# A change to a kernel

A Trainium2 kernel in raw Bass. Each change is traced through the code before it is run; then its result is given, and at the end why.

## The inputs

From the reference program:

~~~python
D_MODEL = 1024
BATCH = 1
SEQ = 128
DEPTH = 2
DEC_BATCH = 1
DEC_SEQ = 128
PAST_LEN = 128
GRID_W = 64
N_BRANCH = 4
BR_W = D_MODEL // N_BRANCH
MLA_HEADS = 4
MLA_NOPE = 64
MLA_ROPE = 32
MLA_QK = MLA_NOPE + MLA_ROPE
MLA_V = BR_W // MLA_HEADS
MLA_Q_LORA = 256
MLA_KV_LORA = 128
SC_W = BR_W
SC_K = 3
NA_HEADS = 4
NA_HD = BR_W // NA_HEADS
NA_W = NA_HEADS * NA_HD
NA_WIN_R = 8
NA_WIN_C = 16
CF_W = BR_W
CF_K = 31
D_FF = 3584
N_EXPERTS = 8
TOP_K = 2
D_FF_E = 3584
N_DENSE = (DEPTH + 1) // 2
N_MOE = DEPTH // 2
ROPE_THETA = 10000.0
EPS = 1e-6
Q_BLOCK = 128
DENSE_SWEEP_KEYS = 2048
_S1 = MLA_Q_LORA
_S2 = _S1 + MLA_KV_LORA + MLA_ROPE
_S3 = _S2 + 3 * SC_W
_S4 = _S3 + 3 * NA_W
_S5 = _S4 + 2 * CF_W
IN_COLS = _S5 + N_BRANCH * D_MODEL
IN_SPLITS = (_S1, _S2, _S3, _S4, _S5)
kernel_name = 'hybrid_diffusion_mla_natten_conv_step'
~~~

The reference program's inputs, by name, type and shape:

~~~text
x_prompt: float32 [1, 128, 1024]
x_sample: float32 [1, 128, 1024]
cache_mla_ckv: float32 [1, 2, 128, 128]
cache_mla_kpe: float32 [1, 2, 128, 32]
cache_na_k: float32 [1, 2, 128, 4, 64]
cache_na_v: float32 [1, 2, 128, 4, 64]
c: float32 [1, 1024]
c_ctx: float32 [1024]
w_ada: float32 [2, 1024, 6144]
b_ada: float32 [2, 6144]
g_norm1: float32 [2, 1024]
w_in: float32 [2, 1024, 6560]
g_qa: float32 [2, 256]
w_uq: float32 [2, 256, 384]
g_kva: float32 [2, 128]
w_ukv: float32 [2, 128, 512]
g_mla_q: float32 [2, 96]
g_mla_k: float32 [2, 96]
sc_w: float32 [2, 3, 256]
g_na_q: float32 [2, 64]
g_na_k: float32 [2, 64]
na_rpb: float32 [2, 4, 15, 31]
cf_w: float32 [2, 31, 256]
cf_b: float32 [2, 256]
cf_ln_g: float32 [2, 256]
cf_ln_b: float32 [2, 256]
w_br: float32 [2, 4, 256, 1024]
w_o: float32 [2, 1024, 1024]
g_norm2: float32 [2, 1024]
w_ff_gate: float32 [1, 1024, 3584]
w_ff_up: float32 [1, 1024, 3584]
w_ff_down: float32 [1, 3584, 1024]
w_router: float32 [1, 1024, 8]
w_e_gate: float32 [1, 8, 1024, 3584]
w_e_up: float32 [1, 8, 1024, 3584]
w_e_down: float32 [1, 8, 3584, 1024]
~~~

## The kernel

This version passes the check below. Parts that the changes do not touch are left out, as marked.

~~~python
import concourse.bass as bass
from concourse import mybir
from contextlib import ExitStack
F32 = mybir.dt.float32
F32R = mybir.dt.float32r
I32 = mybir.dt.int32
ALU = mybir.AluOpType
ACT = mybir.ActivationFunctionType
AX = mybir.AxisListType
P = 128
D = 1024
KT = D // P
TOK = 128
NT = 2 * TOK
DEPTH = 2
GRID_W = 64
# ... lines 17 to 24 left out
NEXP = 8
STRIP = 32
# ... lines 27 to 48 left out
RAW = 3
HALF = 2048
# ... lines 51 to 56 stand in the diff
K_COS, K_SIN = 640, 656
K_KEPT = 672
# ... lines 59 to 61 left out
M_TOK, M_SC, M_CF, M_GATE, M_BR, M_O, M_HALVES = 0, 5, 8, 10, 26, 30, 34
def ffn_order():
    order = []
    for c in range(CHUNKS):
        order += [("gate", c), ("up", c)]
        if c:
            order.append(("down", c - 1))
    order.append(("down", CHUNKS - 1))
# ... lines 70 to 75 left out
STEPS = 2 * PAIRS + 1
E_LOADS = [(_kind, _q) for _q in range(2) for _kind in ("up", "gate")]
for _q in range(2, STEPS):
    E_LOADS += [("up", _q), ("gate", _q), ("down", _q - 2)]
E_LOADS += [("down", STEPS - 2), ("down", STEPS - 1)]
# ... lines 81 to 87 left out
B_GATE, B_UP, B_TURN, B_Y, B_SIDE, B_LAST = 0, 1, 2, 3, 5, 7
B_LATE, B_LATE_UP = B_SIDE, B_SIDE + 1
UP_PARTS = (B_GATE, B_UP, B_LATE)
Y_PARTS = (B_Y, B_Y + 1, B_LAST)
# ... lines 92 to 101 stand in the diff
                               ("down", 2), ("gate", 5), ("down", 3), ("gate", 6)]):
    ADA_FF[2 * FFN.index((_k, _c))] = [(1, _n)]
ADA_MIX1 = [(1, 10), (1, 11)]
ADA_BANK = (7, 4, 5, 6, 7, 7, 4, 7, 4, 7, 4, 5) \
# ... lines 106 to 112 stand in the diff
def plan_slots():
    slots = []
    for l in range(DEPTH):
        h = 0
        for kind, i, n in MIXER:
            for k in range(h, h + n):
                slots += [("ada", a, c, 0) for a, c in ada_before("mix", l, k)]
            slots.append((kind, l, i, n))
            h += n
        if l == 0:
            for j, (kind, c) in enumerate(FFN):
                for k in (2 * j, 2 * j + 1):
                    slots += [("ada", a, b, 0) for a, b in ada_before("ff", 0, k)]
                slots.append((kind, 0, c, 2))
    return slots
SLOTS = plan_slots()
SLOT_OF = []
# ... lines 130 to 132 left out
ADA_UNIT = []
MIX, FF = [[], []], []
for _s, (_kind, _l, _i, _n) in enumerate(SLOTS):
    FIRST_HALF.append(len(SLOT_OF))
    if _kind == "ada":
        ADA_SLOT.append(_s)
        ADA_UNIT.append((_l, _i))
    for _h in range(_n):
        _phase, _halves = ("ff", FF) if _kind in ("gate", "up", "down") else ("mix", MIX[_l])
        ROLE.append((_phase, _l, len(_halves)))
        _halves.append(len(SLOT_OF))
        SLOT_OF.append((_s, _h))
HALVES = len(SLOT_OF)
def units_before(H):
    return [ADA_UNIT.index(u) for u in ada_before(*ROLE[H])] if 0 <= H < HALVES else []
def ada_bank(a):
    return ADA_BANK[a]
def merged_at(h):
    first = 2 * (h - M_BR) - 2
    return range(max(first, 0), KT if h == M_O - 1 else first + 2)
# ... lines 153 to 155 left out
def build(nc, x_prompt, x_sample, cache_mla_ckv, cache_mla_kpe, cache_na_k, cache_na_v, c, c_ctx,
          w_ada, b_ada, g_norm1, w_in, g_qa, w_uq, g_kva, w_ukv, g_mla_q, g_mla_k, sc_w,
# ... lines 158 to 160 left out
    with ExitStack() as ctx:
        def sb(name, shape, dt=F32):
            return ctx.enter_context(nc.sbuf_tensor(name, shape, dt))
        def sem(name):
            return ctx.enter_context(nc.semaphore(name))
        raw = sb("raw", [P, RAW, 2 * HALF])
# ... lines 167 to 174 left out
        scaleT = sb("scaleT", [P, 2, KT, 2])
# ... lines 176 to 178 left out
        with ExitStack() as dense:
            whi = dense.enter_context(nc.sbuf_tensor("whi", [P, PIECES, PIECE], F32R))
            wlo = dense.enter_context(nc.sbuf_tensor("wlo", [P, PIECES, PIECE], F32R))
            acts_hi = dense.enter_context(nc.sbuf_tensor("acts_hi", [P, 2 * HALF], F32R))
            acts_lo = dense.enter_context(nc.sbuf_tensor("acts_lo", [P, 2 * HALF], F32R))
            xT = dense.enter_context(nc.sbuf_tensor("xT", [P, KT, NT], F32))
            KV = dense.enter_context(nc.sbuf_tensor("KV", [P, 3, 512], F32))
            tokN = dense.enter_context(nc.sbuf_tensor("tokN", [P, 2, 768], F32))
# ... lines 187 to 193 left out
            cond32 = dense.enter_context(nc.sbuf_tensor("cond32", [P, KT, 32], F32))
# ... lines 195 to 201 left out
        e_raw = sb("e_raw", [P, E_SLOTS - RAW, 2 * HALF])
# ... lines 203 to 206 left out
        e_slot = [raw[:, (len(SLOTS) + n) % RAW, :] for n in range(RAW)] \
            + [e_raw[:, n, :] for n in range(E_SLOTS - RAW)]
        ident = consts[:, K_ID:K_ID + P]
        sq = big[:, 0:2048].rearrange("p (k t) -> p k t", k=KT)
        hF = big[:, 2048:4096].rearrange("p (k t) -> p k t", k=KT)
# ... lines 212 to 215 left out
        cf = big[:, 7168:8192].rearrange("p (b t) -> p b t", b=4)
# ... lines 217 to 229 left out
        brow = tokN[0:48, 0, 0:128]
# ... lines 231 to 239 left out
        xe = KTf[:, 0:KT * P].rearrange("p (k s) -> p k s", k=KT)
# ... lines 241 to 252 left out
        wr = qk[:, 0:64].rearrange("p (k e) -> p k e", k=KT)
# ... lines 254 to 269 left out
        pairs = qk[:, 410:474].rearrange("p (a e) -> p a e", a=NEXP)
        before = big[:, 2048:2048 + 64 * LEVELS * LEVELS].rearrange("p (a e) -> p a e", a=8 * LEVELS)
# ... lines 272 to 274 left out
        gate2 = [gate2_b[:, n, :] for n in range(2)]
        vals = qk[:, 740:740 + 6 * NEXP].rearrange("p (q t e) -> p q t e", q=3, t=2)
# ... lines 277 to 282 stand in the diff
         ada_used, v_turned, v_kept, x_turned, x_kept, ada_kept, ada_turned, mod_kept,
         sq_done, stat_done, ms_done, sd_done, hF_done, h_hi, h_lo, drained, xv_read,
         proj_read, pair_sum, merged_f, merged_hi, merged_lo, wo_read) = map(sem, (
# ... lines 286 to 290 left out
        (stats_in, squared, qa_normed, na_ready, hank_in, bias_turned, bias_kept, latent_turned, latent_kept,
# ... lines 292 to 294 left out
         stored) = map(sem, (
# ... lines 296 to 300 left out
        (ff_sum, selg_done, counted, step_done, ff_act_done, ff_hid_done, ff_hi, ff_lo, ff_read, lg_done, h2_turned, h2_kept,
         mask_done, pos_done, tab_done, staged, sel_done, selT_t, selT_kept, xe_t, xe_kept,
         gate_done, up_done, part_done, up_parted, up_sum, e_hid, e_turn, e_kept, down_done, y_parted, y_first, y_kept, sc_fill,
         res_turned, res_kept, sc_gated, pair_exp, item_added, out_ready, y_stored) = map(sem, (
# ... lines 305 to 308 left out
        def cols(w, l, a, n):
            return w[l, :, a:a + n].rearrange("(k p) n -> p k n", p=P)
# ... lines 311 to 320 stand in the diff
                return (8, 256 if i else 512), cols(w_in, l, C_SC + 512 * i, 256 if i else 512)
            if kind == "cf":
                return (8, 512), cols(w_in, l, C_CF, 512)
            if kind == "gates":
                return (8, 512), cols(w_in, l, C_GATE + 512 * i, 512)
            if kind == "branch":
                return (8, 512), w_br[l].rearrange("n (k p) d -> p (n k) d", p=P)[:, :, 512 * i:512 * i + 512]
            if kind == "out":
                return (8, 512), cols(w_o, l, 512 * i, 512)
            if kind == "gate":
                return (8, 512), cols(w_ff_gate, 0, 512 * i, 512)
# ... lines 332 to 349 stand in the diff
        def e_load(kind, ch, i):
            j = E_LOADS.index((kind, ch))
# ... lines 352 to 358 stand in the diff
            return (1, 2, 5, 6)[m]
        def ff_used(kind, ch):
# ... lines 361 to 363 left out
        def _(sp):
            sp.dma_start(consts[:, :], shape_consts[:, 0:K_KEPT]).then_inc(consts_in, 16)
# ... lines 366 to 376 stand in the diff
                    sp.dma_start(xtok[:, 0, :], x_prompt[0]).then_inc(x_in, 16)
                    sp.dma_start(xtok[:, 1, :], x_sample[0]).then_inc(x_in, 16)
            def given_back(j, i):
                kind, ch = E_LOADS[j]
                if kind == "down":
                    sp.wait_ge(down_done, i * CHUNKS + (ch + 1))
                elif ch % 2 == 0 and ch < STEPS - 1:
                    sp.wait_ge(step_done, i * PAIRS + (ch // 2 + 1))
                else:
                    sp.wait_ge(gate_done, i * CHUNKS + (ch + 1))
                    sp.wait_ge(up_done, i * CHUNKS + (ch + 1))
            def item_loads(e, i):
                for j, (kind, ch) in enumerate(E_LOADS):
                    if kind == "down":
                        src = w_e_down[0, bass.ds(e, 1), 512 * ch:512 * ch + 512, :]\
                            .rearrange("a (p k) n -> p (a k) n", p=P)
                    else:
                        w = w_e_gate if kind == "gate" else w_e_up
                        src = w[0, bass.ds(e, 1), :, 512 * ch:512 * ch + 512] if ch == STEPS - 1 else \
                            w[0, bass.ds(e, 1), :, 1024 * (ch // 2):1024 * (ch // 2) + 1024]
                        src = src.rearrange("a (p k) n -> p (a k) n", p=P)
                        if ch < STEPS - 1:
                            src = src[:, 4 * (ch % 2):4 * (ch % 2) + 4, :]
                    if not isinstance(i, int):
                        given_back((j - LOOP_SLOTS) % LOADS, i if j >= LOOP_SLOTS else i - 1)
                    elif LOADS * i + j >= E_SLOTS:
                        prior = LOADS * i + j - E_SLOTS
                        given_back(prior % LOADS, prior // LOADS)
                    elif j < RAW:
                        s = len(SLOTS) - RAW + j
                        sp.wait_ge(lo_piece, 2 * (FIRST_HALF[s] + SLOTS[s][3]))
                    elif j == RAW:
                        sp.wait_ge(piece_used, 2 * HALVES)
                    elif j == RAW + 4:
                        sp.wait_ge(stored, 64 * DEPTH)
                        sp.wait_ge(res_turned, 4)
                        sp.wait_ge(hF_done, 16)
                    sp.dma_start(e_load(kind, ch, i)[1], src)\
                        .then_inc(e_landed[e_place(j, i)], 16)
            item_loads(0, 0)
            sp.wait_ge(tab_done, 1)
            n_items = sp.value_load(itab[0:1, 0:1], min_val=NEXP, max_val=ITEMS)
            for i in range(1, FIXED):
                item_loads(sp.value_load(itab[0:1, i + 1:i + 2], min_val=0, max_val=NEXP - 1), i)
            with sp.Fori(FIXED, n_items) as i:
                e = sp.value_load(itab[0:1, bass.ds(i + 1, 1)], min_val=0, max_val=NEXP - 1)
                item_loads(e, i)
            for r in range(4):
                half = slice(512 * (r // 2), 512 * (r // 2) + 512)
                sp.wait_ge(out_ready, r + 1)
                sp.dma_start((y_prompt, y_sample)[r % 2][0, :, half], acc[:, r % 2, half]).then_inc(y_stored, 16)
            sp.wait_ge(y_stored, 64)
            sp.wait_ge(stored, 64 * DEPTH)
        @block.gpsimd
        def _(pool):
# ... lines 432 to 436 left out
            def load_vectors(l):
                for src, at, n in ((g_norm1[l], V_N1, 8), (g_norm2[l], V_N2, 8), (g_qa[l], V_QA, 2),
                                   (cf_b[l], V_CFB, 2), (cf_ln_g[l], V_LNG, 2), (cf_ln_b[l], V_LNB, 2)):
                    pool.dma_start(vrow[at:at + n, :], src.rearrange("(k p) -> k p", p=P)).then_inc(vrow_in, 16)
# ... lines 441 to 447 left out
            for l in range(DEPTH):
                if l:
                    pool.wait_ge(piece_used, 2 * (MIX[l - 1][-1] + 1))
                else:
                    pool.wait_ge(ada_used, ADA_FIRST)
                for dst, src in ((wuq[:, :, :], w_uq[l].rearrange("(k p) n -> p k n", p=P)),
# ... lines 454 to 459 left out
                    pool.dma_start(dst, src).then_inc(small_in, 16)
                pool.dma_start(ckc, cache_mla_ckv[0, l]).then_inc(cache_in, 16)
                pool.dma_start(kpc, cache_mla_kpe[0, l]).then_inc(cache_in, 16)
                for rq in range(2):
                    for rk in range(2):
                        src = bass.AP(na_rpb.tensor, l * 1860 + (rk - rq + 7) * 31 + 15 - (GRID_W - 1),
                                      [[1, GRID_W], [465, HEADS], [1, GRID_W]])
                        pool.dma_start(hank[rq * 64:rq * 64 + 64, :, rk * 64:rk * 64 + 64], src)\
# ... lines 468 to 488 left out
                pool.dma_start(new_na_k[0, l].rearrange("s h d -> s (h d)"), tokN[:, 0, 256:512])\
                    .then_inc(stored, 16)
                pool.dma_start(new_na_v[0, l].rearrange("s h d -> s (h d)"), tokN[:, 0, 512:768])\
# ... lines 492 to 495 left out
                for j in range(KT):
# ... lines 497 to 502 left out
            pool.wait_ge(piece_used, 2 * (MIX[-1][-1] + 1))
# ... lines 504 to 506 left out
        def _(act):
            def flat2(a):
                return a.rearrange("p a b -> p (a b)")
# ... lines 510 to 517 stand in the diff
                act.activation(h, part, ACT.Copy).then_inc(hi_piece, 1)
            act.wait_ge(cond_turned, 1)
            act.activation(small[:, 64:80], ps[:, 7, 0:16], ACT.Tanh, scale=0.5).then_inc(cond_th, 1)
# ... lines 521 to 523 left out
                    act.activation(flat2(xT[:, 2 * b:2 * b + 2, :]), ps[:, b, :], ACT.Copy).then_inc(x_kept, 1)
            def square(p):
                act.activation(sq[:, 2 * p:2 * p + 2, :], xT[:, 2 * p:2 * p + 2, :], ACT.Square).then_inc(sq_done, 1)
# ... lines 527 to 534 stand in the diff
            def keep_vectors(m):
                dst, n = (badaT[:, m // 2, :], 48) if m % 2 else (vecT[:, m // 2, :], V_ROWS)
                act.wait_ge(v_turned, m + 1)
                act.activation(dst, ps[:, vector_bank(m), 0:n], ACT.Copy).then_inc(v_kept, 1)
            def keep_ada(a):
                act.wait_ge(ada_used, a + 1)
                if a >= 2:
                    act.wait_ge(ada_turned, a - 1)
                act.activation(ada_row(a), ps[:, ada_bank(a), :], ACT.Copy).then_inc(ada_kept, 1)
            def evac(l, f, dst, func=ACT.Copy, n=512, scale=1.0):
                act.wait_ge(piece_used, filled(l, f))
                act.activation(dst, ps[:, f % 4, 0:n], func, scale=scale).then_inc(drained, 1)
            def squares(dst, src, kept):
                act.wait_ge(drained, kept)
                act.activation(dst, src, ACT.Square).then_inc(squared, 1)
# ... lines 550 to 560 left out
            def exps(u, scale):
                act.wait_ge(max_done, u + 1)
                for s in range(3):
                    for h in range(HEADS):
                        b = HEADS * s + h
                        src = sbias[:, TOK * h:TOK * h + TOK] if u % 2 and s == 1 else \
                            ps[:, 5 + s, TOK * h:TOK * h + TOK]
                        act.activation(Pr[:, s, h, :], src, ACT.Exp, bias=small[:, 60 + b:61 + b], scale=scale,
# ... lines 569 to 574 left out
            def out_hi(u):
                act.wait_ge(o_turned, u + 1)
# ... lines 577 to 592 stand in the diff
                                       scale=vecT[:, l, V_QA + k:V_QA + k + 1]).then_inc(latent_kept, 1)
                    act.activation(ckvT, ps[:, 5, 0:384], ACT.Copy).then_inc(latent_kept, 1)
                if h == 4:
                    evac(l, 4, tokN[:, :, 512:768])
# ... lines 597 to 604 left out
                if h == 5:
                    act.wait_ge(qkv_done, 2 * l + 2)
                    act.activation(KV[:, 2, :], ps[:, 4, :], ACT.Copy).then_inc(qkv_kept, 1)
                    squares(na_sq, tokN[:, :, 0:512], 25 * l + 4)
                if h in (5, 6):
                    evac(l, h, flat2(bc[:, 2 * (h - 5):2 * (h - 5) + 2, :]))
                if h == 8:
                    evac(l, 8, flat2(cf[:, 0:2, :]))
                    keep_heads(2 * l, QK, True)
                if h == 9:
                    evac(l, 9, flat2(cf[:, 2:4, :]), ACT.Tanh, scale=0.5)
                    keep_heads(2 * l, QK, False)
                if M_GATE <= h < M_BR:
# ... lines 618 to 623 left out
                    evac(l, h, flat2(gates[:, n, j:j + 2, :]), ACT.Tanh, scale=0.5)
# ... lines 625 to 661 left out
            def ff_task(hh):
# ... lines 663 to 669 left out
                if kind == "up":
                    act.wait_ge(ff_hid_done, 2 * ch + q + 1)
                    if ch >= 2:
                        act.wait_ge(piece_used, ff_used("down", ch - 2))
# ... lines 674 to 686 left out
            keep_ada(0)
# ... lines 688 to 690 left out
                square(p)
            keep_ada(1)
# ... lines 693 to 703 stand in the diff
                    task(H - 1)
                    hi(H, 0)
                    norm_root(n)
                    hi(H, 1)
                else:
                    for c_ in range(2):
                        hi(H, c_)
# ... lines 711 to 717 stand in the diff
            norm_root(3)
            act.activation(small[:, 190:191], minus_half[:, :], ACT.Exp)
            act.wait_ge(stored, 64 * DEPTH)
            for n, b in enumerate(RES_BANKS):
                t, half = res_part(n)
                dst = gate2[t] if n >= 4 else acc[:, t, :]
                act.wait_ge(res_turned, n + 1)
                act.activation(dst[:, 512 * half:512 * half + 512], ps[:, b, :], ACT.Copy).then_inc(res_kept, 1)
            act.wait_ge(hF_done, 16)
            for n, b in enumerate((0, 2, 1, 3)):
                act.wait_ge(h2_turned, n + 1)
                half = slice(64 * (b % 2), 64 * (b % 2) + 64)
                act.activation(h2tok[:, b // 2, :].rearrange("t (k q) -> t q k", k=KT)[:, half, :],
                               ps[:, 4 + b, :].rearrange("t (q k) -> t q k", k=KT), ACT.Copy)\
# ... lines 732 to 739 left out
            def moved(dst, to, n, src):
                return act.activation(dst[to:to + n, :], src, ACT.Copy)
            def experts(i, u, more):
                S = strips_of(i)
                rows = STRIP * S
                def silu(ch, bank):
                    act.wait_ge(gate_done, i * CHUNKS + (ch + 1))
                    return act.activation(e_gates[ch % 2][0:rows, :], ps[0:rows, bank, :], ACT.Silu)
# ... lines 748 to 756 left out
                def lone_ready(ch):
                    at = 2 * STRIP * (ch % 2)
                    bank = lone_bank(ch)
                    act.wait_ge(gate_done, i * CHUNKS + (ch + 1))
                    act.activation(e_gates[ch % 2][0:rows, :], ps[at:at + STRIP, bank, :], ACT.Silu)
# ... lines 762 to 764 left out
                    moved(up_part, 0, rows, ps[at + STRIP:at + 2 * STRIP, bank, :]).then_inc(up_parted, 1)
# ... lines 766 to 771 left out
                for p in range(PAIRS):
# ... lines 773 to 775 left out
                    elif S == 2:
# ... lines 777 to 799 left out
                elif S == 2:
# ... lines 801 to 833 left out
        def _(dve):
            links = [0]
            def link(ins):
                links[0] += 1
                ins.then_inc(dve_link, 1)
                dve.wait_ge(dve_link, links[0])
            tt, ts, stt = dve.tensor_tensor, dve.tensor_scalar, dve.scalar_tensor_tensor
            def lo(H, c_):
                part, h, w = piece(H, c_)
                dve.wait_ge(hi_piece, 2 * H + c_ + 1)
                tt(w, part, h.bitcast(F32), ALU.subtract).then_inc(lo_piece, 1)
# ... lines 845 to 849 left out
            def keep_modulation(a):
                l, c_ = ADA_UNIT[a]
                dve.wait_ge(ada_turned, a + 1)
                dve.wait_ge(v_kept, 2 * l + 2)
                groups = ps[:, ada_bank(a), :].rearrange("p (m j g) -> p m g j", m=4, j=4)[:, :, 0:2, :]
                m = modT[:, l, 4 * c_:4 * c_ + 4, :]
                link(dve.tensor_reduce(m, groups, AX.X, ALU.add))
                tt(m, m, badaT[:, l, 4 * c_:4 * c_ + 4].unsqueeze(2).to_broadcast([P, 4, 2]), ALU.add)\
                    .then_inc(mod_kept, 1)
# ... lines 859 to 861 left out
            def norm_scale(n, k, count):
                l, s = divmod(n, 2)
                dve.wait_ge(mod_kept, (k // 2 + 2, 10, 16, 24)[n])
                at = (V_N2 if s else V_N1) + k
                link(stt(scaleT[:, s, k:k + count, :], modT[:, l, 24 * s + 8 + k:24 * s + 8 + k + count, :], 1.0,
                         vecT[:, l, at:at + count].unsqueeze(2).to_broadcast([P, count, 2]), ALU.add, ALU.mult))
            def norm_unit(k):
                return tt(hF[:, k:k + 2, :], xT[:, k:k + 2, :], rstd.unsqueeze(1).to_broadcast([P, 2, NT]), ALU.mult)
            def norm_modulate(n, k):
                l, s = divmod(n, 2)
                for kk in range(k, k + 2):
                    for g in range(2):
                        part = hF[:, kk, TOK * g:TOK * g + TOK]
                        ins = ts(part, part, scaleT[:, s, kk, g:g + 1], modT[:, l, 24 * s + kk, g:g + 1],
                                 ALU.mult, ALU.add)
                ins.then_inc(hF_done, 1)
            def norm_lo(n, k):
                dve.wait_ge(h_hi, 4 * n + k // 2 + 1)
                tt(hT_lo[:, k:k + 2, :], hF[:, k:k + 2, :], hT_hi[:, k:k + 2, :].bitcast(F32), ALU.subtract)\
                    .then_inc(h_lo, 1)
            def norm_root_inverse(n):
                dve.wait_ge(sd_done, n + 1)
                link(dve.reciprocal(rstd, rstd))
            def norm_apply(n, H=None):
                norm_scale(n, 0, KT)
                norm_root_inverse(n)
                link(norm_unit(0))
                norm_modulate(n, 0)
                for k in range(0, KT, 2):
                    if k + 2 < KT:
                        ins = norm_unit(k + 2)
                        if n < 3:
                            norm_lo(n, k)
                            if k == 0:
                                lo(H, 1)
                        link(ins)
# ... lines 898 to 918 stand in the diff
                dve.wait_ge(squared, 3 * l + 1)
                s = qk[:, 0:768].rearrange("p (g d) -> p g d", g=2)
# ... lines 921 to 961 left out
            def rope(l):
                def trig(at):
                    return consts[:, at:at + 16].rearrange("p (a f) -> p a f", a=2).unsqueeze(1)\
# ... lines 965 to 987 left out
            def na_norm(l):
                dve.wait_ge(pool_pow, 3 * l + 3)
                x = tokN[:, :, 0:512].rearrange("p g (a d) -> p g a d", d=HD)
# ... lines 991 to 997 left out
            def softmax_max(u, scale):
# ... lines 999 to 1007 left out
                for s in range(3):
                    src = sbias if u % 2 and s == 1 else ps[:, 5 + s, :]
                    ins = dve.tensor_reduce(small[:, 92 + 4 * s:96 + 4 * s],
                                            src.rearrange("p (h k) -> p h k", h=HEADS), AX.X, ALU.max)
# ... lines 1012 to 1033 left out
            def tap(l, pad, taps, row, k, tile):
                src = pad[:, tile, :, k:k + TOK]
                dst = two(conv[:, tile, :])
                w = vecT[:, l, row + 2 * k + tile:row + 2 * k + tile + 1]
                if k:
                    dve.wait_ge(conv_v, conv_ops[0] - 1)
                    ins = stt(dst, src, w, dst, ALU.mult, ALU.add)
                else:
                    ins = ts(dst, src, w, None, ALU.mult)
# ... lines 1043 to 1049 left out
                tt(bc[:, 0:2, :], bc[:, 0:2, :], conv[:, :, :], ALU.mult).then_inc(b_ready, 1)
            def branch_d(l, first, last):
# ... lines 1052 to 1058 stand in the diff
                if h == 6:
                    na_stats(l)
# ... lines 1061 to 1075 left out
                if h == 11:
                    dve.wait_ge(drained, 25 * l + 9)
                    for tile in range(2):
                        ins = stt(cfpad[:, tile, :, 15:15 + TOK], two(cf[:, 2 + tile, :]), 1.0,
                                  two(cf[:, tile, :]), ALU.add, ALU.mult)
# ... lines 1081 to 1140 left out
                if M_BR <= h < M_O:
                    for j in (2 * (h - M_BR), 2 * (h - M_BR) + 1):
                        dve.wait_ge(piece_used, 2 * MIX[l][h] + j % 2 + 1)
# ... lines 1144 to 1151 left out
                if M_O <= h:
                    dve.wait_ge(piece_used, 2 * (MIX[l][h] + 1))
# ... lines 1154 to 1160 left out
            def ff_task(hh):
# ... lines 1162 to 1175 left out
                if hh == FFN_HALVES - 1:
                    for j in range(KT):
                        if j == KT - 2:
                            dve.wait_ge(piece_used, ff_used("down", CHUNKS - 1))
                        elif j % 2 == 0:
# ... lines 1181 to 1188 left out
            def task(H):
                phase, l, n = ROLE[H]
                if phase == "mix":
                    mixer_task(l, n)
# ... lines 1193 to 1206 stand in the diff
                    norm_mean(n)
                    lo(H, 0)
# ... lines 1209 to 1214 left out
            def rconst(at, n):
                return rconsts[:, at - K_KEPT:at - K_KEPT + n]
# ... lines 1217 to 1234 left out
            def slots_of(dst, src, q, S, done):
                rows = STRIP * S
                for t in range(2):
                    ins = ts(dst[:, t, 0:rows], iota[:, 0:rows], src[:, 0, t:t + 1], src[:, q, t:t + 1], ALU.is_equal,
# ... lines 1239 to 1254 left out
            def staged_select(n, src, S):
                dve.tensor_copy(stage, src).then_inc(staged, 1)
# ... lines 1257 to 1268 left out
            link(tt(pairs, row(key), column(key), ALU.is_gt))
            link(dve.tensor_reduce(order, pairs, AX.X, ALU.add))
# ... lines 1271 to 1318 left out
            def add_scattered(i, done, parts=range(4), banks=SCATTER_BANKS):
                for r in parts:
                    half = slice(512 * (r // 2), 512 * (r // 2) + 512)
                    part = acc[:, r % 2, half]
                    gated = ps[:, banks[r], :]
                    dve.wait_ge(sc_fill, i * 4 + (r + 1))
                    tt(gated, gated, gate2[r % 2][:, half], ALU.mult).then_inc(sc_gated, 1)
                    dve.wait_ge(sc_gated, i * 4 + (r + 1))
                    tt(part, gated, part, ALU.add).then_inc(done, 1)
            def four(a):
                return a.rearrange("r (q k) -> r q k", k=4)
            def experts(i, u, more):
                S = strips_of(i)
# ... lines 1332 to 1369 left out
        def _(pe):
# ... lines 1371 to 1377 left out
            def tok(g):
# ... lines 1379 to 1397 left out
            def turn_ada(a):
                pe.wait_ge(ada_kept, a + 1)
                for q in range(4):
                    ins = turn(ps[:, ada_bank(a), P * q:P * q + P], ada_row(a)[:, P * q:P * q + P])
                ins.then_inc(ada_turned, 1)
            def ada(a):
                s = ADA_SLOT[a]
                bank = ada_bank(a)
                pe.wait_ge(raw_landed[s % RAW], 16 * (s // RAW + 1))
                if a == 4:
                    pe.wait_ge(qkv_kept, 2)
                elif a == 5:
                    pe.wait_ge(probs_kept, 6)
                elif a == 6:
                    pe.wait_ge(o_lo, 2)
                elif a in (7, 8, 9):
                    pe.wait_ge(mod_kept, a - 1)
                elif a in (10, 11):
                    pe.wait_ge(mod_kept, 10)
                elif a >= 22:
                    pe.wait_ge(ff_read, 4)
                elif a >= 12:
                    kind, ch = FFN[sorted(ADA_FF)[a - 11] // 2]
                    pe.wait_ge(ff_act_done, 2 * ch if kind == "gate" else 2 * ch + 4)
                for r in range(2):
                    for j in range(4):
                        k = 4 * r + j
                        ins = mm(ps[32 * j:32 * j + 32, bank, :], cond32[:, k, :], raw[:, s % RAW, 512 * k:512 * k + 512],
                                 start=(r == 0), stop=(r == 1))
                ins.then_inc(ada_used, 1)
            def stat(n, pairs=range(4)):
                for p in pairs:
                    pe.wait_ge(sq_done, 4 * n + p + 1)
                    for k in (2 * p, 2 * p + 1):
                        ins = mm(ps[:, 0, 0:NT], ones[:, :], sq[:, k, :], start=(k == 0), stop=(k == KT - 1))
                    if p == 3:
                        ins.then_inc(stat_done, 1)
            def normed(n, k):
                pe.wait_ge(h_lo, 4 * n + k // 2 + 1)
            def free_bank(l, f):
                if f - 4 == 7:
                    pe.wait_ge(xv_read, l + 1)
                elif f >= 4:
# ... lines 1441 to 1488 left out
            def na_q(g, h):
                return tokN[:, g, HD * h:HD * h + HD]
            def na_k(s, h):
                return tokN[:, s, 256 + HD * h:256 + HD * h + HD] if s < 2 else nakc[:, HD * h:HD * h + HD]
# ... lines 1493 to 1504 stand in the diff
                        pe.wait_ge(mod_kept, 24)
                    for k in range(2):
# ... lines 1507 to 1512 left out
                if h == 4:
# ... lines 1514 to 1516 left out
                    for g in range(2):
                        for k in range(2):
                            mm(ps[:, 6 + g, 0:384], qaT[:, k, tok(g)], wuq[:, k, :], start=(k == 0), stop=(k == 1))
                    for s in range(2):
                        ins = mm(ps[:, 4 + s, :], ckvT[:, tok(s)], wukv[:, :], start=True, stop=True)
# ... lines 1522 to 1554 left out
                if h == 20:
                    weigh(2 * l + 1, na_v)
# ... lines 1557 to 1562 left out
                if h == 22:
                    pe.wait_ge(ln_sq_done, l + 1)
                    for tile in range(2):
                        ins = mm(ps[:, 6, 0:NT], ones[:, :], ln_sq[:, NT * tile:NT * tile + NT],
                                 start=(tile == 0), stop=(tile == 1))
# ... lines 1568 to 1574 stand in the diff
                    free_bank(l, h)
                if h == M_BR:
# ... lines 1577 to 1580 left out
                if h == M_O:
                    pe.wait_ge(proj_read, 8 * l + 7)
# ... lines 1583 to 1595 stand in the diff
                        for g in range(2):
                            a = 256 * g + P * c_
                            for k in range(KT):
                                ins = mm3(ps[:, 0, a:a + P], hT_hi[:, k, tok(g)], hT_lo[:, k, tok(g)],
                                          wh[:, k, :], wl[:, k, :], k == 0, k == KT - 1)
                    elif kind == "branch":
                        j = 2 * (h - M_BR) + c_
                        if j >= 2:
                            pe.wait_ge(proj_read, 8 * l + j - 1)
                        for n in range(4):
                            for k in range(2):
                                ins = mm3(ps[:, 2 * c_ + n // 2, NT * (n % 2):NT * (n % 2) + NT],
                                          wh[:, 2 * n + k, :], wl[:, 2 * n + k, :],
                                          br_hi[:, 2 * n + k, :], br_lo[:, 2 * n + k, :], k == 0, k == 1)
                    else:
                        bank = h - M_O if kind == "out" else h % 4
                        for k in range(KT):
                            if h == M_O and c_ == 0:
                                pe.wait_ge(merged_lo, 8 * l + k + 1)
                            ins = mm3(ps[:, bank, NT * c_:NT * c_ + NT], wh[:, k, :], wl[:, k, :],
                                      hT_hi[:, k, :], hT_lo[:, k, :], k == 0, k == KT - 1)
                    ins.then_inc(piece_used, 1)
                    if c_ == (h == 0):
                        for a in units:
                            turn_ada(a)
            def ff(hh):
                kind, ch = FFN[hh // 2]
                q = hh % 2
                if kind == "down":
                    pe.wait_ge(ff_lo, 2 * ch + q + 1)
                    pe.wait_ge(mod_kept, 12)
                elif ch:
# ... lines 1628 to 1632 left out
                for c_ in range(2):
                    pe.wait_ge(lo_piece, 2 * FF[hh] + c_ + 1)
                    _, wh, wl = piece(FF[hh], c_)
                    if kind == "down":
                        x = 4 * (ch % 2) + 2 * q + c_
                        first, last = (ch, q, c_) == (0, 0, 0), (ch, q, c_) == (CHUNKS - 1, 1, 1)
                        for j in range(KT):
# ... lines 1640 to 1644 left out
                    else:
                        bank = 2 * (kind == "up") + q
                        for k in range(KT):
                            if hh == c_ == 0 and k % 2 == 0:
                                normed(1, k)
                            ins = mm3(ps[:, bank, NT * c_:NT * c_ + NT], wh[:, k, :], wl[:, k, :],
                                      hT_hi[:, k, :], hT_lo[:, k, :], k == 0, k == KT - 1)
                    ins.then_inc(piece_used, 1)
                    if c_ == (hh == 0):
                        for a in units_before(FF[hh]):
                            turn_ada(a)
            pe.wait_ge(cond_ready, 1)
            ada(0)
            turn_x()
            turn_ada(0)
            ada(1)
            pe.wait_ge(setup, 2)
            stat(0)
            turn_ada(1)
# ... lines 1664 to 1680 stand in the diff
                    mixer_half(l, h)
                    attention_step(l, h)
# ... lines 1683 to 1685 left out
            for n, b in enumerate(RES_BANKS):
                t, half = res_part(n)
                if n >= 6:
                    pe.wait_ge(res_kept, RES_BANKS.index(b) + 1)
                for k in range(4 * half, 4 * half + 4):
                    out = ps[:, b, P * (k % 4):P * (k % 4) + P]
                    if n < 4:
                        ins = turn(out, xT[:, k, tok(t)])
# ... lines 1694 to 1697 left out
            for p in range(4):
                pe.wait_ge(hF_done, 12 + p + 1)
                for k in (2 * p, 2 * p + 1):
                    for g in range(2):
                        ins = mm(ps[:, 2 * g, 256:264], hF[:, k, tok(g)], wr[:, k, :], start=(k == 0),
                                 stop=(k == KT - 1))
# ... lines 1704 to 1707 left out
                for g in range(2):
                    for k in (2 * p, 2 * p + 1):
                        ins = turn(ps[:, 4 + 2 * g + k // 4, P * (k % 4):P * (k % 4) + P], hF[:, k, tok(g)])
# ... lines 1711 to 1719 left out
            def gather(n, S, turned):
                rows = STRIP * S
                pe.wait_ge(sel_done, n)
                for k in range(KT):
# ... lines 1724 to 1731 left out
            def strip(bank, t):
                return ps[STRIP * t:STRIP * t + STRIP, bank, :]
# ... lines 1734 to 1743 left out
            def gate_up(S, q, i, u):
# ... lines 1745 to 1748 left out
                k0, depth = (0, KT) if single else (4 * (q % 2), 4)
# ... lines 1750 to 1755 left out
                def cols(w, k, n):
                    return w[:, k, 512 * n:512 * n + 512]
                if S == 4:
                    for n in range(wide):
                        for w, bank, done in ((wg, (B_GATE, B_LATE)[n], gate_done), (wu, (B_UP, B_LATE_UP)[n], up_done)):
                            for k in range(depth):
                                for t in range(4):
                                    ins = mm(strip(bank, t), tokens(k0 + k, t), cols(w, k, n), start=first and k == 0,
# ... lines 1764 to 1766 left out
                if S == 3 and single:
                    for r in range(12):
# ... lines 1769 to 1773 left out
                        w, bank, k, end = (wg, B_GATE, r, 7) if r < 8 else (wu, B_UP, r - 8, 3)
# ... lines 1775 to 1778 left out
                if S == 3 and not single:
                    for r in range(12):
                        n, k = divmod(r, 4)
                        w, half, bank, done = ((wg, 0, B_GATE, gate_done), (wu, 0, B_UP, up_done),
# ... lines 1783 to 1794 left out
                if S == 2:
                    for n in range(wide):
                        bank = short_bank(ch + n)
# ... lines 1798 to 1825 left out
            def down(S, ch, i, u):
# ... lines 1827 to 1831 left out
                def half(k, n):
# ... lines 1833 to 1868 left out
            def experts(i, u, more):
                S = strips_of(i)
# ... lines 1871 to 1942 left out
~~~

## The check

Each version is built for the chip and then run in the instruction-level simulator with its race detector on. The run must end, and the outputs must be finite and agree with the reference within bounds. A version can fail by a data race, a semaphore race, a deadlock, NaN or inf, wrong values, a read of memory that it has not written, or a refusal by the build. The simulator fills memory that was never written with NaN and refuses most reads of bytes that still belong to an earlier tile.

## Change 1, to the kernel above

~~~diff
--- before.py
+++ after.py
@@ -51,6 +51,7 @@
 PIECE = HALF // 2
 PIECES = 4
 C_QA, C_SC, C_NA, C_CF, C_GATE = 0, 416, 1184, 1952, 2464
+TOK_W, NAQK_W = 416, 512
 V_N1, V_N2, V_QA, V_CFB, V_LNG, V_LNB, V_SC, V_CF = 0, 8, 16, 18, 20, 22, 24, 30
 V_ROWS = V_CF + 2 * CFK
 K_ID, K_UP, K_IOTA, K_MASK, K_FLIP = 0, 128, 256, 384, 512
@@ -92,10 +93,11 @@
 SCATTER_BANKS = (B_Y, B_Y + 1, B_Y, B_Y + 1)
 SCATTER_LAST = (B_TURN, B_GATE, B_Y, B_Y + 1)
 E_SELECT = 2
-MIXER = [("tok", 0, 2), ("na_qk", 0, 2), ("na_v", 0, 1), ("sc", 0, 2), ("sc", 1, 1), ("cf", 0, 2)] \
+MIXER = [("in", 0, 2), ("in", 1, 2), ("na_v", 0, 1), ("sc", 0, 2), ("sc", 1, 1), ("cf", 0, 2)] \
     + [("gates", c, 2) for c in range(8)] + [("branch", c, 2) for c in range(2)] + [("out", c, 2) for c in range(2)]
-ADA_LEAD = (0, 2, 1, 3)
-ADA_FIRST = len(ADA_LEAD)
+ADA_LEAD = (0, 2)
+ADA_SECOND = (1, 3)
+ADA_FIRST = len(ADA_LEAD) + len(ADA_SECOND)
 ADA_MIX = {6: 4, 22: 5, 24: 6, 26: 7, 28: 8, 30: 9}
 ADA_FF = {0: [(0, 10), (0, 11)]}
 for _n, (_k, _c) in enumerate([("gate", 1), ("gate", 2), ("down", 0), ("gate", 3), ("down", 1), ("gate", 4),
@@ -106,7 +108,9 @@
     + tuple(1 if FFN[n // 2][0] == "gate" else 0 for n in sorted(ADA_FF)[1:]) + (4, 5)
 def ada_before(phase, l, n):
     if phase == "mix" and l == 0:
-        return [(0, c) for c in ADA_LEAD] if n == 0 else [(0, ADA_MIX[n])] if n in ADA_MIX else []
+        if n in (0, 2):
+            return [(0, c) for c in (ADA_SECOND if n else ADA_LEAD)]
+        return [(0, ADA_MIX[n])] if n in ADA_MIX else []
     if phase == "mix":
         return ADA_MIX1 if n == 0 else []
     return ADA_FF.get(n, [])
@@ -277,6 +281,7 @@
         mask = vals[:, 1, :, :]
         stage = qk[:, 1000:1006].rearrange("p (q t) -> p q t", q=3)
         raw_landed = [sem(f"raw_landed{i}") for i in range(RAW)]
+        naqk_landed = sem("naqk_landed")
         e_landed = [sem(f"e_landed{i}") for i in range(E_SLOTS)]
         (hi_piece, lo_piece, piece_used, consts_in, x_in, cond_in, vrow_in, small_in,
          nacache_in, cache_in, router_in, setup, pool_pow, dve_link, cond_turned, cond_th, cond_ready, bada_in,
@@ -311,10 +316,6 @@
         def slot_parts(kind, l, i):
             if kind == "ada":
                 return (8, 512), cols(w_ada, l, 512 * i, 512)
-            if kind == "tok":
-                return (8, 416), cols(w_in, l, C_QA, 416)
-            if kind == "na_qk":
-                return (8, 512), cols(w_in, l, C_NA, 512)
             if kind == "na_v":
                 return (8, 256), cols(w_in, l, C_NA + 512, 256)
             if kind == "sc":
@@ -332,18 +333,23 @@
             if kind == "up":
                 return (8, 512), cols(w_ff_up, 0, 512 * i, 512)
             return (4, 1024), w_ff_down[0, 512 * i:512 * i + 512, :].rearrange("(k p) n -> p k n", p=P)
+        def in_half(s, h):
+            at, w = (4 * TOK_W, NAQK_W) if h else (0, TOK_W)
+            return raw[:, s % RAW, at:at + 4 * w].rearrange("p (k n) -> p k n", k=4)
         def piece(H, c_):
             s, h = SLOT_OF[H]
             kind, _, i, _ = SLOTS[s]
             buf = (2 * H + c_) % PIECES
-            width = {"tok": 416, "na_v": 256, "down": 1024}.get(kind, 256 if kind == "sc" and i else 512)
+            if kind == "in":
+                k, w = 2, (TOK_W, NAQK_W)[h]
+                part = in_half(s, h)[:, 2 * c_:2 * c_ + 2, :]
+                return (part,) + tuple(x[:, buf, 0:k * w].rearrange("p (k n) -> p k n", k=k) for x in (whi, wlo))
+            width = {"na_v": 256, "down": 1024}.get(kind, 256 if kind == "sc" and i else 512)
             depth = 4 if kind == "down" else 8
             whole = raw[:, s % RAW, 0:depth * width].rearrange("p (k n) -> p k n", k=depth)
             n = 2 * h + c_
             if kind == "down":
                 k, w, part = 1, 1024, whole[:, n:n + 1, :]
-            elif kind in ("tok", "na_qk"):
-                k, w, part = 2, width, whole[:, 2 * n:2 * n + 2, :]
             else:
                 k, w, part = 8, P, whole[:, :, P * n:P * n + P]
             return (part,) + tuple(x[:, buf, 0:k * w].rearrange("p (k n) -> p k n", k=k) for x in (whi, wlo))
@@ -352,7 +358,7 @@
             k = 8 if kind != "down" and ch == STEPS - 1 else 4
             return j, e_slot[e_place(j, i)].rearrange("p (k n) -> p k n", k=k)
         def filled(l, f):
-            return 2 * (MIX[l][1 if f < 2 else 3 if f < 4 else f] + 1)
+            return 2 * (MIX[l][2 if f < 2 else 3 if f < 4 else f] + 1)
         def ada_row(a):
             return mid_row if a == ADA_FIRST else arow[:, a % 2, :]
         def vector_bank(m):
@@ -366,11 +372,17 @@
             sp.dma_start(vrow[0:8, :], c_ctx.rearrange("(k p) -> k p", p=P)).then_inc(cond_in, 16)
             sp.dma_start(vrow[8:16, :], c[0].rearrange("(k p) -> k p", p=P)).then_inc(cond_in, 16)
             for s, (kind, l, i, n) in enumerate(SLOTS):
-                (k, w), src = slot_parts(kind, l, i)
                 if s >= RAW and SLOTS[s - RAW][0] == "ada":
                     sp.wait_ge(ada_used, ADA_SLOT.index(s - RAW) + 1)
                 elif s >= RAW:
                     sp.wait_ge(lo_piece, 2 * (FIRST_HALF[s - RAW] + SLOTS[s - RAW][3]))
+                if kind == "in":
+                    sp.dma_start(in_half(s, 0), cols(w_in, l, C_QA, TOK_W)[:, 4 * i:4 * i + 4, :])\
+                        .then_inc(raw_landed[s % RAW], 16)
+                    sp.dma_start(in_half(s, 1), cols(w_in, l, C_NA, NAQK_W)[:, 4 * i:4 * i + 4, :])\
+                        .then_inc(naqk_landed, 16)
+                    continue
+                (k, w), src = slot_parts(kind, l, i)
                 dst = raw[:, s % RAW, 0:k * w].rearrange("p (k n) -> p k n", k=k)
                 sp.dma_start(dst, src).then_inc(raw_landed[s % RAW], 16)
                 if s == 0:
@@ -510,8 +522,12 @@
             def flat3(a):
                 return a.rearrange("p a b c -> p (a b c)")
             def hi(H, c_):
-                s, _ = SLOT_OF[H]
-                act.wait_ge(raw_landed[s % RAW], 16 * (s // RAW + 1))
+                s, half = SLOT_OF[H]
+                kind, l, i, _ = SLOTS[s]
+                if kind == "in" and half:
+                    act.wait_ge(naqk_landed, 16 * (2 * l + i + 1))
+                else:
+                    act.wait_ge(raw_landed[s % RAW], 16 * (s // RAW + 1))
                 part, h, _ = piece(H, c_)
                 if 2 * H + c_ >= PIECES:
                     act.wait_ge(piece_used, 2 * H + c_ - PIECES + 1)
@@ -527,8 +543,8 @@
             def norm_root(n):
                 act.wait_ge(ms_done, n + 1)
                 act.activation(rstd, rstd, ACT.Sqrt).then_inc(sd_done, 1)
-            def norm_hi(n):
-                for p in range(4):
+            def norm_hi(n, pairs=range(4)):
+                for p in pairs:
                     act.wait_ge(hF_done, 4 * n + p + 1)
                     act.activation(hT_hi[:, 2 * p:2 * p + 2, :], hF[:, 2 * p:2 * p + 2, :], ACT.Copy)\
                         .then_inc(h_hi, 1)
@@ -577,16 +593,16 @@
                 act.activation(flat2(br_hi[:, 4 * (u % 2):4 * (u % 2) + 2, :]), ps[:, 4, :], ACT.Copy)\
                     .then_inc(o_hi, 1)
             def mixer_task(l, h):
-                if h == 1:
+                if h == 2:
                     for g in range(2):
                         evac(l, g, tokA[:, g, :], n=416)
                     squares(qk[:, 0:768].rearrange("p (g d) -> p g d", g=2), tokA[:, :, 0:384], 25 * l + 2)
+                if h == 3:
+                    for g in range(2):
+                        evac(l, 2 + g, tokN[:, g, 0:512])
                     act.wait_ge(bias_turned, l + 1)
                     act.activation(bias[:, :, :].rearrange("p h k -> p (h k)"), ps[:, 6, :], ACT.Copy)\
                         .then_inc(bias_kept, 1)
-                if h == 3:
-                    for g in range(2):
-                        evac(l, 2 + g, tokN[:, g, 0:512])
                     act.wait_ge(latent_turned, l + 1)
                     for k in range(2):
                         act.activation(qaT[:, k, :], ps[:, 4, 256 * k:256 * k + 256], ACT.Copy,
@@ -693,11 +709,13 @@
             keep_vectors(0)
             keep_vectors(1)
             norm_root(0)
-            keep_ada(2)
-            keep_ada(3)
             for H in range(HALVES):
                 n = norm_before(H)
-                if H > 1:
+                if H == 2:
+                    keep_ada(2)
+                    keep_ada(3)
+                    norm_hi(0, (2, 3))
+                elif H > 3:
                     for a in units_before(H - 1):
                         keep_ada(a)
                 if n:
@@ -711,7 +729,7 @@
                     if H:
                         task(H - 1)
                 if n is not None:
-                    norm_hi(n)
+                    norm_hi(n, range(4) if n else range(2))
                     if n == 2:
                         act.wait_ge(stored, 64)
             task(HALVES - 1)
@@ -898,21 +916,21 @@
                         norm_modulate(n, k + 2)
                     elif n < 3:
                         norm_lo(n, k)
-            def first_norm():
-                norm_root_inverse(0)
-                for k in range(0, KT, 2):
-                    ins = norm_unit(k)
-                link(ins)
-                for half in range(2):
-                    for a in (2 * half, 2 * half + 1):
-                        keep_modulation(a)
-                    norm_scale(0, 4 * half, 4)
-                    for k in (4 * half, 4 * half + 2):
-                        norm_modulate(0, k)
-                    for k in (4 * half, 4 * half + 2):
-                        if half == 0:
-                            lo(0, k // 2)
-                        norm_lo(0, k)
+            def first_norm(half):
+                if half == 0:
+                    norm_root_inverse(0)
+                    for k in range(0, KT, 2):
+                        ins = norm_unit(k)
+                    link(ins)
+                for a in (2 * half, 2 * half + 1):
+                    keep_modulation(a)
+                norm_scale(0, 4 * half, 4)
+                for k in (4 * half, 4 * half + 2):
+                    norm_modulate(0, k)
+                for k in (4 * half, 4 * half + 2):
+                    if half == 0:
+                        lo(0, k // 2)
+                    norm_lo(0, k)
             def wide_col(a, n):
                 return a.unsqueeze(2).to_broadcast([P, a.shape[1], n])
             def latents(l):
@@ -1052,7 +1070,7 @@
                 for n in range(first, last):
                     tap(l, cfpad, CFK, V_CF, n // 2, n % 2)
             def mixer_task(l, h):
-                if h == 1:
+                if h == 2:
                     latents(l)
                 if h == 5:
                     head_stats(l)
@@ -1193,14 +1211,16 @@
                 else:
                     ff_task(n)
             norm_mean(0)
-            first_norm()
+            first_norm(0)
             for H in range(HALVES):
                 n = norm_before(H)
+                if H == 2:
+                    first_norm(1)
                 if H and not n:
                     for c_ in range(2):
                         lo(H, c_)
                     task(H - 1)
-                for a in units_before(H - 1) if H > 1 else ():
+                for a in units_before(H - 1) if H > 3 else ():
                     keep_modulation(a)
                 if n:
                     task(H - 1)
@@ -1493,12 +1513,11 @@
             def na_v(s, h):
                 return tokN[:, s, 512 + HD * h:512 + HD * h + HD] if s < 2 else navc[:, HD * h:HD * h + HD]
             def attention_step(l, h):
-                if h == 1:
+                if h == 3:
                     pe.wait_ge(hank_in, 64 * (l + 1))
                     pe.wait_ge(mod_kept, ADA_FIRST)
                     mm(ps[:, 6, :], consts[:, K_FLIP:K_FLIP + P], KV[:, 2, :], start=True, stop=True)\
                         .then_inc(bias_turned, 1)
-                if h == 3:
                     pe.wait_ge(qa_normed, l + 1)
                     pe.wait_ge(cache_in, 32 * (l + 1))
                     if l:
@@ -1568,7 +1587,7 @@
                     ins.then_inc(ln_sqsum, 1)
             def mixer_half(l, h):
                 H = MIX[l][h]
-                units = units_before(H) if l or h else ()
+                units = units_before(H) if l or h > 2 else ()
                 kind, _, i, _ = SLOTS[SLOT_OF[H][0]]
                 q = SLOT_OF[H][1]
                 if kind == "na_v" or kind in ("sc", "cf", "gates"):
@@ -1583,13 +1602,12 @@
                 for c_ in range(2):
                     pe.wait_ge(lo_piece, 2 * H + c_ + 1)
                     _, wh, wl = piece(H, c_)
-                    if kind in ("tok", "na_qk"):
+                    if kind == "in":
                         for g in range(2):
-                            bank, n = (2 + g, 512) if kind == "na_qk" else (g, 416)
-                            if h < 2:
-                                normed(2 * l, 4 * q + 2 * c_)
+                            bank, n = (2 + g, NAQK_W) if q else (g, TOK_W)
+                            normed(2 * l, 4 * i + 2 * c_)
                             for k in range(2):
-                                kk = 4 * q + 2 * c_ + k
+                                kk = 4 * i + 2 * c_ + k
                                 ins = mm3(ps[:, bank, 0:n], hT_hi[:, kk, tok(g)], hT_lo[:, kk, tok(g)],
                                           wh[:, k, :], wl[:, k, :], kk == 0, kk == KT - 1)
                     elif kind == "na_v":
@@ -1664,17 +1682,19 @@
             pe.wait_ge(x_kept, 4)
             turn_vectors(0)
             turn_vectors(1)
-            ada(2)
-            turn_ada(2)
-            ada(3)
-            turn_ada(3)
             for H in range(HALVES):
                 phase, l, h = ROLE[H]
                 n = norm_before(H)
                 if n is not None:
                     if n:
                         stat(n)
-                if H:
+                if H == 1:
+                    ada(2)
+                elif H == 2:
+                    turn_ada(2)
+                    ada(3)
+                    turn_ada(3)
+                elif H:
                     for a in units_before(H):
                         ada(a)
                 if phase == "mix":
~~~

### Trace

1. The hunks in order.
 - Constants: `TOK_W, NAQK_W = 416, 512`.
 - `MIXER`: "tok" and "na_qk" become ("in",0,2) and ("in",1,2), each slot holding four k-rows of both matrices. `ADA_LEAD` is split in two, with `ADA_FIRST` still 4.
 - `ada_before`: layer 0 gives units at n=0 and n=2.
 - New semaphore `naqk_landed`.
 - `slot_parts` drops "tok" and "na_qk"; `in_half`, `piece`: views into `raw`, `whi`, `wlo`.
 - `filled`: the first pair of banks is filled at half 2.
 - SP: two DMAs per "in" slot, on `raw_landed` and `naqk_landed`.
 - ACT: `hi` waits, `norm_hi` in parts, tasks h=1 to h=2, bias copy to h=3, `keep_ada(2/3)` at H=2.
 - DVE: `first_norm` in halves, `latents` at h=2.
 - PE: bias matmul at h=3, `normed` on all four halves, ada 2 and 3 inside the loop.

2. Slots of layer 0. The order is 0 ada(0,0), 1 ada(0,2), 2 in0, 3 ada(0,1), 4 ada(0,3), 5 in1, 6 na_v. Ada unit order stays 0,2,1,3, so `ADA_BANK` indices hold: ada 2 uses bank 5 and ada 3 bank 6. Slots 3 and 4 reuse raw 0 and 1 after `ada_used` 1 and 2. Slot 5 reuses raw 2 after `lo_piece` 2*(0+2)=4, which covers both halves of in0.

3. Shapes. `in_half` spans 4*416=1664 floats and then 4*512=2048, ending at 3712 of the 4096 in a raw row. A piece is 2*416=832 or 2*512=1024 floats, and `PIECE` is 1024. `part`, `wh` and `wl` are all [P,2,w]. The bytes fit.

4. Does the start deadlock? DVE `first_norm(0)` waits ada_turned 1 and 2, then mod_kept 2 (k=0 gives 0+2), both served before the PE loop. ACT does hi(0,0), hi(0,1), `norm_hi(0, range(2))`, which waits hF_done 1 and 2. DVE's `lo(0,0)`, `lo(0,1)` follow hi_piece 1 and 2. PE half 0 needs `normed` counts h_lo 1 and 2, which DVE has given; half 1 asks the same.

5. Does H=2 close? PE issues `ada(2)` at H=1, and slot 3 has landed independently of slot 5. ACT at H=2 runs `keep_ada(2)`, needing ada_used 3 and ada_turned 1. PE `turn_ada(2)` follows, then `ada(3)`, ACT `keep_ada(3)`, `turn_ada(3)`. DVE `first_norm(1)` gets ada_turned 3 and 4, reaches mod_kept 4, and `norm_scale(0,4,4)` asks 4//2+2=4. ACT's remaining `norm_hi(0,(2,3))` gives h_hi 3 and 4, and PE half 2 waits h_lo 3 and 4. No cycle appears. The guards `H > 3` and `h > 2` stop units 2 and 3 from being kept or turned twice.

6. Banks. Tok columns accumulate in banks 0 and 1 over halves 0 and 2, start at kk=0, stop at kk=7; na_qk in banks 2 and 3 over halves 1 and 3. Between those halves no printed matmul writes the same bank: ada 2 and 3 use 5 and 6. `filled` then asks for piece_used through half 2 for f<2 and half 3 for f<4, the completing halves. Vector banks 1 and 2 are read by `keep_vectors` earlier on ACT than the hi pieces that half 0 needs.

7. Bias at h=3. Its matmul into bank 6 waits `mod_kept` 4, so ada 3's bank has been read. ACT copies bias after the evacuations of banks 2 and 3 and before waiting on `latent_turned`; PE issues bias before the latents. DVE `latents` at task 2 waits `squared`, which ACT's task 2 makes after half 2. The drained counts 2 and 4 keep their order. The first reader after bank 6 is rewritten at h=4 sits behind left-out waits.

8. `naqk_landed`. SP gives `.then_inc(naqk_landed, 16)` for every in slot, and ACT waits `16 * (2 * l + i + 1)`: 16, 32, 48, 64. Can the wait for one be met by increments of another? In layer 0, slot 5 is issued after `lo_piece` 4. Those lo pieces follow hi(1,·), which waited for 16, so in1's increments start only after the wait on 16 is done. Layer 0 closes.

9. Layer 1. `ADA_MIX1` puts (1,10) and (1,11) at n=0, so the tail is s0 ada(22), s0+1 ada(23), s0+2 in0, s0+3 in1. SP for in1 looks at slot s0+3-3=s0, which is an ada, so it waits only `ada_used` for ada 22. PE issues ada 22 at H=MIX[1][0], before `mixer_half(1,0)`; that needs nothing from in0's second half. So SP may issue in1's na_qk DMA while in0's na_qk DMA is still in flight.

10. Both then increment one semaphore from 32. ACT's `hi` for half 1 of in0 waits for 48, while the two DMAs together bring it to 64. The Trainium skill's DMA page says a DMA's semaphore is raised by engines that finish independently and that two DMAs in flight on one semaphore can satisfy a wait before the first has fully landed; it also says one issuing queue does not order completions. Is there a line between them? The tok DMA of in1 sits on its own `raw_landed[s % RAW]`, which SP does not wait for. No other wait stands between the two DMA issues. The wait on 48 can therefore be met by in1's increments, with in0's na_qk bytes unread by any ordering. `raw_landed` escapes this, since adjacent slots use different semaphores and a reuse waits `lo_piece` or `ada_used`.

11. Weighing. Shapes, accumulation, the split norm and the ada interleave close on printed lines. The shared `naqk_landed` does not close in layer 1: an intermediate wait with two unordered 16-increments outstanding. The unprotected read of raw data follows from the same cause, but the semaphore ambiguity comes first. The forecast is a semaphore race reported at the layer 1 in slots.

Verdict before the run: it fails with a semaphore race (chance of passing: 8 in 100).

### Result

The version failed with a semaphore race.

~~~text
SemaphoreRace: Activation (I-2087) waits for semaphore $103 naqk_landed >= 48, which can be met by SP (I-184) (incremented it to 48) and also by SP (I-187) (incremented it to 64): on hardware the wait may pass after either.
~~~

## Trying a fix

Steps 9 and 10 found this fault. In layer 1, SP I-184 and I-187 fit the na_qk loads of in0 and in1, raising `naqk_landed` to 48 and 64; Activation I-2087 waits for 48. Each slot index needs its own semaphore, so both loads can stay in flight together.

~~~diff
--- before.py
+++ after.py
@@ -282,5 +282,5 @@
         stage = qk[:, 1000:1006].rearrange("p (q t) -> p q t", q=3)
         raw_landed = [sem(f"raw_landed{i}") for i in range(RAW)]
-        naqk_landed = sem("naqk_landed")
+        naqk_landed = [sem(f"naqk_landed{i}") for i in range(2)]
         e_landed = [sem(f"e_landed{i}") for i in range(E_SLOTS)]
         (hi_piece, lo_piece, piece_used, consts_in, x_in, cond_in, vrow_in, small_in,
@@ -381,5 +381,5 @@
                         .then_inc(raw_landed[s % RAW], 16)
                     sp.dma_start(in_half(s, 1), cols(w_in, l, C_NA, NAQK_W)[:, 4 * i:4 * i + 4, :])\
-                        .then_inc(naqk_landed, 16)
+                        .then_inc(naqk_landed[i], 16)
                     continue
                 (k, w), src = slot_parts(kind, l, i)
@@ -526,5 +526,5 @@
                 kind, l, i, _ = SLOTS[s]
                 if kind == "in" and half:
-                    act.wait_ge(naqk_landed, 16 * (2 * l + i + 1))
+                    act.wait_ge(naqk_landed[i], 16 * (l + 1))
                 else:
                     act.wait_ge(raw_landed[s % RAW], 16 * (s // RAW + 1))
~~~

Each semaphore gets 16 once per layer. The layer 1 loads are issued after SP has waited for `lo_piece` counts of later slots, which follow ACT's layer 0 waits, so the waits for 16 and 32 are each met by one load only. No new wait appears, so no new cycle. The cost is one more semaphore, and a fault hidden behind this report, such as a bank or scratch alias in left-out lines, remains the main risk. Chance of passing: 86 in 100.

The patched version passed the check.

The run confirms that one semaphore per slot index removes the report, and the check finds no second fault; the patched version was not run on a chip. The patch cures the fault: the load of the other slot index no longer raises the semaphore that a wait reads, and the increments for one index in the two layers are ordered. It adds no wait and keeps both layer 1 loads free to overlap, at the price of one more semaphore. A wait by SP between the two loads would also order them, giving up that overlap.

## Why change 1 failed

The rule is in the message and matches the Trainium skill's DMA page: a wait must not be satisfiable by different unordered increments. Before the change, each of these slots made one load on `raw_landed[s % RAW]`: adjacent slots had different semaphores, and a reuse waited for `lo_piece` or `ada_used`.

A chip would be exposed too: early completions of the later load can fill the count, so `hi` could read stale `raw`. How often the loads overlap there was not measured.

The trace in hindsight. The forecast was right. Steps 9 and 10 decided it and hold; step 8 correctly cleared layer 0.

Step 7 left the later readers of bank 6 to left-out waits; the patched version keeps that code, so the check settles the doubt in the simulator only. The unprotected read of `raw` named in step 11 has the same cause, and the patched version does not have it.

To carry over. When a change adds a DMA stream that shares one completion semaphore across slots, check for every consecutive pair, in each layer, that the later DMA's issue is ordered after the wait on the earlier count, or after the completion of the loads which that wait counts; reordered slots can make one layer safe and another not.
